# A change to a kernel

A Trainium2 kernel in raw Bass. Each change is traced through the code before it is run; then its result is given, and at the end why.

## The inputs

From the reference program:

~~~python
D_MODEL = 1024
BATCH = 1
SEQ = 256
DEPTH = 1
PLE_DIM = 256
EPS = 1e-6
GLA_HEADS = 4
GLA_DK = 128
GLA_DV = 256
GLA_QK_W = GLA_HEADS * GLA_DK
GLA_V_W = GLA_HEADS * GLA_DV
GLA_RANK = 16
GLA_TAU = 16.0
GLA_CHUNK = 64
ATT_GROUPS = ((128, 1), (512, 4), (2048, 16))
ATT_HEADS_PER_GROUP = 4
ATT_HEAD_DIM = 64
ATT_HEADS = ATT_HEADS_PER_GROUP * len(ATT_GROUPS)
ATT_W = ATT_HEADS * ATT_HEAD_DIM
ATT_OUT_W = ATT_HEADS_PER_GROUP * ATT_HEAD_DIM
ROT_DIM = ATT_HEAD_DIM // 4
ROPE_THETA = 500000.0
N_EXPERTS = 32
TOP_K = 4
D_EXPERT = D_MODEL
SWIGLU_ALPHA = 1.702
SWIGLU_LIMIT = 7.0
IN_SPLITS = (GLA_QK_W, GLA_QK_W, GLA_V_W, GLA_V_W, 2 * GLA_RANK, ATT_W, ATT_W, ATT_W, D_MODEL, D_MODEL)
IN_COLS = sum(IN_SPLITS)
kernel_name = 'hybrid_gla_dilated_moe_encoder'
_drawn_inputs = setup_inputs
def setup_inputs(seed: int = 0) -> dict:
    key = jax.random.key(seed)
    ks = jax.random.split(key, 24)
    f32 = jnp.float32
    nrm = lambda kk, shape, scale: jax.random.normal(kk, shape, f32) * scale
    gain = lambda kk, shape: 1.0 + 0.02 * jax.random.normal(kk, shape, f32)
    return {
        'x': nrm(ks[0], (BATCH, SEQ, D_MODEL), 1.0),
        'p': nrm(ks[1], (DEPTH, BATCH, SEQ, PLE_DIM), 1.0),
        'positions': jnp.tile(jnp.arange(SEQ, dtype=jnp.int32)[None, :], (BATCH, 1)),
        'norm_mix': gain(ks[2], (DEPTH, D_MODEL)),
        'w_in': nrm(ks[3], (DEPTH, D_MODEL, IN_COLS), D_MODEL ** -0.5),
        'gla_fgate_up': nrm(ks[4], (DEPTH, 2, GLA_RANK, GLA_QK_W), GLA_RANK ** -0.5),
        'gla_fgate_bias': nrm(ks[5], (DEPTH, 2, GLA_QK_W), 0.1),
        'gla_out_norm': gain(ks[6], (DEPTH, GLA_HEADS, GLA_DV)),
        'w_branch_gla': nrm(ks[7], (DEPTH, GLA_V_W, D_MODEL), GLA_V_W ** -0.5),
        'w_branch_attn': nrm(ks[8], (DEPTH, ATT_OUT_W, D_MODEL), ATT_OUT_W ** -0.5),
        'w_out': nrm(ks[9], (DEPTH, D_MODEL, D_MODEL), D_MODEL ** -0.5),
        'norm_ffn': gain(ks[10], (DEPTH, D_MODEL)),
        'router_w': nrm(ks[11], (DEPTH, D_MODEL, N_EXPERTS), D_MODEL ** -0.5),
        'router_b': nrm(ks[12], (DEPTH, N_EXPERTS), 0.01),
        'expert_w1': nrm(ks[13], (DEPTH, N_EXPERTS, D_MODEL, 2 * D_EXPERT), D_MODEL ** -0.5),
        'expert_b1': nrm(ks[14], (DEPTH, N_EXPERTS, 2 * D_EXPERT), 0.01),
        'expert_w2': nrm(ks[15], (DEPTH, N_EXPERTS, D_EXPERT, D_MODEL), D_EXPERT ** -0.5),
        'expert_b2': nrm(ks[16], (DEPTH, N_EXPERTS, D_MODEL), 0.01),
        'norm_ple': gain(ks[17], (DEPTH, D_MODEL)),
        'ple_gate_w': nrm(ks[18], (DEPTH, D_MODEL, D_MODEL), D_MODEL ** -0.5),
        'ple_proj': nrm(ks[19], (DEPTH, PLE_DIM, D_MODEL), PLE_DIM ** -0.5),
        'norm_final': gain(ks[20], (D_MODEL,)),
    }
def setup_inputs(seed=0):
    import zlib
    import numpy as np
    out = dict(_drawn_inputs(seed))
    spreads = {}
    factors = {'gla_out_norm': 3.437,
     'expert_b1': 8.0,
     'expert_b2': 8.0,
     'norm_ple': 152.118,
     'norm_final': 25.695}
    for name, (base, spread) in spreads.items():
        noise = np.random.default_rng([zlib.crc32(name.encode()), seed]).standard_normal(out[name].shape)
        drawn = base * np.exp(spread * noise) if base else spread * noise
        out[name] = jnp.asarray(drawn.astype(out[name].dtype))
    for name, factor in factors.items():
        out[name] = (out[name] * factor).astype(out[name].dtype)
    return out
~~~

## The kernel

This version passes the check below. Parts that the changes do not touch are left out, as marked.

~~~python
from contextlib import ExitStack
import math
import numpy as np
import concourse.bass as bass
from concourse import mybir
F32 = mybir.dt.float32
BF16 = mybir.dt.bfloat16
I32 = mybir.dt.int32
U32 = mybir.dt.uint32
ALU = mybir.AluOpType
ACT = mybir.ActivationFunctionType
AX = mybir.AxisListType.X
P = 128
D = 1024
SEQ = 256
NT = SEQ // P
KC = D // P
EPS = 1e-6
BANK = 512
GH, DK, DV = 4, 128, 256
RANK = 16
# ... lines 22 to 32 left out
NE, TOPK = 32, 4
CAP = 64
PAIRS = NE // 2
# ... lines 36 to 38 left out
C_Q, C_K = 0, GH * DK
C_V = C_K + GH * DK
C_R = C_V + GH * DV
C_LOW = C_R + GH * DV
# ... lines 43 to 46 left out
SLABS = [(C_LOW, 2 * RANK, True), (C_Q, 512, True), (C_K, 512, True), (C_V, 512, False), (C_V + 512, 512, False),
# ... lines 48 to 54 left out
def build(nc, x, p, positions, norm_mix, w_in, fgate_up, fgate_bias, out_norm, w_gla, w_att, w_out, norm_ffn,
          router_w, router_b, w1, b1, w2, b2, norm_ple, ple_gate_w, ple_proj, norm_final, out):
    with ExitStack() as ctx:
        def sb(name, shape, dt=F32):
            return ctx.enter_context(nc.sbuf_tensor(name, shape, dt))
        def sem(name):
            return ctx.enter_context(nc.semaphore(name))
# ... lines 62 to 64 left out
        def at(kib, n):
            return AREA[:, kib * 256:kib * 256 + n]
        def slot(i, n, base=0):
# ... lines 68 to 70 left out
        W_A = slot(0, KC * D).rearrange("p (k n) -> p k n", k=KC)
# ... lines 72 to 87 left out
        QKAT = slot(4, 12 * SEQ).rearrange("p (c s) -> p c s", s=SEQ)
        SCO = [slot(4, 768, 3072), slot(4, 768, 3840)]
        PROB = [slot(4, 768, 4608), slot(4, 768, 5376)]
        PT = slot(4, 6 * SEQ, 6144).rearrange("p (c s) -> p c s", s=SEQ)
        YAT = slot(4, 2 * SEQ, 7680).rearrange("p (c s) -> p c s", s=SEQ)
        X = at(0, 2048).rearrange("p (t d) -> p t d", t=NT)
        H = at(8, 2048).rearrange("p (t d) -> p t d", t=NT)
        HT = at(16, 2048).rearrange("p (k s) -> p k s", k=KC)
        QK_T = at(24, 2048)
        YT = at(24, 2048).rearrange("p (k s) -> p k s", k=KC)
        V = at(32, 2048).rearrange("p (t d) -> p t d", t=NT)
        R = at(40, 2048).rearrange("p (t d) -> p t d", t=NT)
        GA = at(48, 2048).rearrange("p (k s) -> p k s", k=KC)
        GB = at(56, 2048).rearrange("p (k s) -> p k s", k=KC)
        QKA = at(64, 3072).rearrange("p (t f) -> p t f", t=NT)
        VA = at(76, 1536).rearrange("p (t f) -> p t f", t=NT)
        AM = at(82, 1536).bitcast(I32).rearrange("p (t j) -> p t j", t=NT)
        W_B = at(88, 2048).rearrange("p (k n) -> p k n", k=2)
        ROTB = [at(8 + 2 * i, 384).rearrange("p (t h j) -> p t h j", t=NT, j=HALF) for i in range(4)]
# ... lines 107 to 113 stand in the diff
        GD = at(74, 512).rearrange("p (e t f) -> p e t f", e=2, t=NT)
# ... lines 115 to 124 stand in the diff
        TRI = sb("TRI", [P, P])
        MF = sb("MF", [P, CH])
        MB = sb("MB", [P, CH])
        IOS = sb("IOS", [P, CAP])
        IO32 = sb("IO32", [P, NE])
        UB = sb("UB", [NE, D])
        VEC = slot(6, P)[0:40, :]
# ... lines 132 to 137 stand in the diff
        SS = sb("SS", [P, 16])
        POSI = sb("POSI", [P, NT], I32)
        POSF = sb("POSF", [P, NT])
# ... lines 141 to 145 left out
        MX = sb("MX", [P, 4 * 8])
        LOG = sb("LOG", [P, NT, NE])
# ... lines 148 to 150 left out
        TW = sb("TW", [P, NT, 8])
        GATES = sb("GATES", [P, NT, NE])
        SEL = sb("SEL", [P, NT, NE])
        RANKS = sb("RANKS", [P, NT, NE])
        GATT = sb("GATT", [NE, SEQ])
        CNT = sb("CNT", [P, 1])
        CNTI = sb("CNTI", [P, 1], I32)
        SELT = sb("SELT", [P, NE], BF16)
        SELE = sb("SELE", [P, 2, CAP], BF16)
        SELI = sb("SELI", [P, 2, NE], I32)
        PS = ctx.enter_context(nc.psum_tensor("PS", [P, 8, BANK], F32))
        def bank(i, n=BANK, base=0):
            return PS[:, i, base:base + n]
        def pair(i):
            return PS[:, i:i + 2, :].rearrange("p b n -> p (b n)")
        dve_step, act_step, pool_step = sem("dve_step"), sem("act_step"), sem("pool_step")
        x_in = [sem("x_in0"), sem("x_in1")]
        vec_in, small_in, pos_in = sem("vec_in"), sem("small_in"), sem("pos_in")
        slab_in = [sem("slab_in0"), sem("slab_in1")]
        wa_in, wb_in, wout_in, p_in, b1_in, b2_in = (sem(n) for n in ("wa_in", "wb_in", "wout_in", "p_in", "b1_in", "b2_in"))
        wg_in, nf_in, u_in, out_written = sem("wg_in"), sem("nf_in"), sem("u_in"), sem("out_written")
        u_zero, consts, iotas = sem("u_zero"), sem("consts"), sem("iotas")
        squares, h_ready, turned, turn_read = sem("squares"), sem("h_ready"), sem("turned"), sem("turn_read")
        inv_ready, rms_ready = sem("inverse_ready"), sem("rms_ready")
        vec_turned, cols_ready = sem("vec_turned"), sem("cols_ready")
        slab_done, slab_act, slab_dve, sil = sem("slab_done"), sem("slab_emptied_act"), sem("slab_emptied_dve"), sem("r_sigmoid")
        z_done, z_read, z_abs, lse_part, g_cum = sem("z_done"), sem("z_read"), sem("z_abs"), sem("z_log"), sem("g_cum")
        diff, expd, expd_used = sem("gla_diff"), sem("gla_exp"), sem("gla_exp_used")
        qt_ready, kst_ready, scores_done, st_ready = sem("qt_ready"), sem("kst_ready"), sem("gla_scores"), sem("st_ready")
        kst_turned, kstok_ready, kv_done, state_ready = sem("kst_turned"), sem("kstok_ready"), sem("kv_done"), sem("state_ready")
        o_done, o_sq, y_ready = sem("o_done"), sem("o_squares"), sem("y_ready")
        ang_ready, trig, rotated = sem("ang_ready"), sem("trig_ready"), sem("rotated")
        qka_turned, qkat_ready = sem("qka_turned"), sem("qkat_ready")
        att_s, att_masked, att_max, att_exp, att_prob = (sem(n) for n in ("att_scores", "att_masked", "att_max", "att_exp", "att_prob"))
        att_t, pt_ready, att_o, yat_ready = sem("att_turned"), sem("pt_ready"), sem("att_out"), sem("yat_ready")
        a_done, a_used, b_done, m_ready = sem("branch_a_done"), sem("branch_a_used"), sem("branch_b_done"), sem("merged")
        mix_done, x_mixed = sem("mix_done"), sem("x_mixed")
        p_turned, ptt_ready, pp_done, pp_ready = sem("p_turned"), sem("ptt_ready"), sem("pp_done"), sem("pp_ready")
        log_done, log_read, logits_max, top_exp = sem("log_done"), sem("log_read"), sem("top_ready"), sem("top_exp")
        sel_ready, rank_done, gatt_done, gatt_ready, b2_done = (sem(n) for n in ("sel_ready", "rank_done", "gatt_done", "gatt_ready", "b2_done"))
        flag_ready, b1p_ready, b2_added = sem("flag_ready"), sem("b1p_ready"), sem("b2_added")
        land = [sem(f"w_land{s}") for s in range(WSLOTS)]
        w_used = sem("w_used")
        onehot, gd_ready, tg_done, gt_ready = sem("onehot_ready"), sem("gd_ready"), sem("gd_turned"), sem("gt_ready")
        ga_done, ht_ready, hid_done, gate_in = sem("gathered"), sem("hte_ready"), sem("hid_done"), sem("gate_ready")
# ... lines 196 to 202 stand in the diff
                count[s.name] = count.get(s.name, 0) + 1
                ins.then_inc(s, 1)
                eng.wait_ge(s, count[s.name])
            return step
        def past(eng, s, n):
            if not isinstance(n, int) or n > 0:
                eng.wait_ge(s, n)
        def runtime_pass(eng, body):
            body(0)
            eng.wait_ge(flag_ready, 1)
            most = eng.value_load(CNTI[0:1, 0:1], min_val=0, max_val=SEQ)
            with eng.If(most > CAP):
# ... lines 215 to 219 left out
        def _(eng):
            for t in range(NT):
                eng.dma_start(X[:, t, :], x[0, t * P:(t + 1) * P, :]).then_inc(x_in[t], 16)
            def load_slab(i):
                c0, w, _ = SLABS[i]
                if i >= 2:
                    eng.wait_ge(slab_done, i - 1)
                eng.dma_start(SLAB[i % 2][:, :, 0:w], w_in[0, :, c0:c0 + w].rearrange("(k p) n -> p k n", p=P)
                              ).then_inc(slab_in[i % 2], 16)
            for i in range(12):
                load_slab(i)
            eng.dma_start(W_B, w_att[0].rearrange("(k p) n -> p k n", p=P)).then_inc(wb_in, 16)
# ... lines 232 to 251 stand in the diff
                        eng.dma_start(RING[:, s, :], w1[0, e, s * P:(s + 1) * P, :]).then_inc(land[s], 16)
                    else:
                        eng.dma_start(RING[:, s, :].rearrange("p (a n) -> p a n", a=2),
                                      w2[0, e, (s - 8) * 2 * P:(s - 7) * 2 * P, :].rearrange("(a p) n -> p a n", p=P)
                                      ).then_inc(land[s], 16)
# ... lines 257 to 262 stand in the diff
                with eng.Fori(first, NE) as e:
                    for s in range(WSLOTS):
                        n = q * NE + e
                        if s == 7:
                            eng.wait_ge(hid_done, n)
                        elif s == WSLOTS - 1:
                            eng.wait_ge(oe_done, n)
# ... lines 270 to 275 stand in the diff
                eng.dma_start(out[0, t * P:(t + 1) * P, :], X[:, t, :]).then_inc(out_written, 16)
            eng.wait_ge(out_written, 16 * NT)
        @block.gpsimd
        def _(eng):
            step = steps(eng, pool_step)
            step(eng.memset(UB[:, :], 0.0), u_zero)
            step(eng.memset(IDENT[:, :], 0.0))
            step(eng.memset(ONES[:, :], 1.0))
            step(eng.memset(TRI[:, :], 1.0))
            step(eng.memset(MF[:, :], 1.0))
            step(eng.memset(MB[:, :], 1.0))
            step(eng.affine_select(out=IDENT[:, :], in_=IDENT[:, :], compare_op=ALU.not_equal, fill=1.0, base=0,
                                   pattern=[[-1, P]], channel_multiplier=1))
            step(eng.affine_select(out=TRI[:, :], in_=TRI[:, :], compare_op=ALU.is_gt, fill=0.0, base=0,
                                   pattern=[[1, P]], channel_multiplier=-1))
            for h in range(2):
                rows = slice(CH * h, CH * h + CH)
                step(eng.affine_select(out=MF[rows, :], in_=MF[rows, :], compare_op=ALU.is_ge, fill=0.0, base=0,
# ... lines 294 to 300 stand in the diff
            eng.wait_ge(b1_in, 48)
            eng.wait_ge(qka_turned, 6)
            step(eng.memset(B1P, 0.0))
            for r in range(3):
                rows = slice(32 * r, 32 * r + 32)
                for part in range(r + 1):
                    step(eng.tensor_copy(B1P[rows, :], B1S[rows, :]), b1p_ready if part == r else pool_step)
                    if part < r:
                        step(eng.tensor_tensor(B1S[rows, :], B1S[rows, :], B1P[rows, :], ALU.subtract))
        @block.scalar
# ... lines 311 to 327 stand in the diff
            for d in range(2):
                eng.dma_start(UB[RANK * d:RANK * d + RANK, 512 * d:512 * d + 512], fgate_up[0, d]).then_inc(u_in, 16)
            eng.dma_start(RW[:, :, :], router_w[0].rearrange("(k p) n -> p k n", p=P)).then_inc(small_in, 16)
            eng.dma_start(RB[:, :], router_b).then_inc(small_in, 16)
# ... lines 332 to 337 left out
            step(act(QK_T[:, 0:1024], pair(b), ACT.Copy, scale=float(DK) ** -0.5), slab_act)
            b = slab_banks(2)
            step(act(QK_T[:, 1024:2048], pair(b), ACT.Copy), slab_act)
            eng.wait_ge(z_done, 1)
            for c in range(8):
                ins = act(G_B0[:, c * SEQ:(c + 1) * SEQ], bank(4 + c // 2, SEQ, c % 2 * SEQ), ACT.Identity,
# ... lines 344 to 346 left out
            step(act(G_B1, G_B1, ACT.Exp, scale=-1.0))
# ... lines 348 to 391 left out
            def soft(h):
                for t in range(NT):
# ... lines 394 to 397 left out
                    step(act(PROB[t], SCO[t], ACT.Exp, scale=HD ** -0.5, bias=MX[:, 8 + u:9 + u],
                             accum_out=MX[:, 16 + u:17 + u]), att_exp)
            def pt_copy(h):
                for t in range(NT):
# ... lines 402 to 404 left out
                    src = PS[:, 4 + 2 * t:6 + 2 * t, :].rearrange("p b n -> p (b n)")[:, 0:768]
                    step(act(PT[:, :, t * P:(t + 1) * P], src.rearrange("p (c i) -> p c i", i=P), ACT.Copy), pt_ready)
# ... lines 407 to 412 left out
            pt_copy(1)
            soft(2)
# ... lines 415 to 428 stand in the diff
                act(SIG, GATE, ACT.Sigmoid, scale=ALPHA).then_inc(sig_ready, 1)
            def a_copy(n):
                eng.wait_ge(at_done, n)
                past(eng, oe_done, n - 1)
                act(AT, bank(5), ACT.Copy).then_inc(at_ready, 1)
            def out_copy(n):
                eng.wait_ge(oe_done, n)
                past(eng, sc_done, 2 * n - 2)
                act(OUTE, bank(4), ACT.Copy).then_inc(oe_ready, 1)
            def moe(q):
                def one(i):
# ... lines 440 to 443 left out
                    act(GT.rearrange("p e t s -> p (e t s)"), bank(4), ACT.Copy).then_inc(gt_ready, 1)
# ... lines 445 to 453 left out
            eng.wait_ge(x_final, 1)
            sum_squares(12, YJUNK, 4)
            for t in range(NT):
# ... lines 457 to 463 stand in the diff
                step(act(SS[:, 14 + t:15 + t], SS[:, 14 + t:15 + t], ACT.Sqrt), rms_ready)
        @block.vector
        def _(eng):
            step = steps(eng, dve_step)
            tt, ts, stt = eng.tensor_tensor, eng.tensor_scalar, eng.scalar_tensor_tensor
            def invert(s, n):
                step(ts(s, s, 1.0 / n, EPS, ALU.mult, ALU.add))
                step(eng.reciprocal(s, s), inv_ready)
                inverted[0] += 1
                eng.wait_ge(rms_ready, inverted[0])
            inverted = [0]
            def normed(col):
                invert(SS[:, col:col + NT], D)
                for t in range(NT):
                    step(ts(H[:, t, :], X[:, t, :], SS[:, col + t:col + t + 1], None, ALU.mult), h_ready)
            def turn_copy(use, dst, col):
                for j in range(4):
                    eng.wait_ge(turned, 4 * use + j + 1)
                    step(tt(dst[:, 2 * j:2 * j + 2, :], bank(4 + j).rearrange("p (c s) -> p c s", c=2),
                            COL[:, col + 2 * j:col + 2 * j + 2].unsqueeze(2).broadcast_to([P, 2, SEQ]), ALU.mult), turn_read)
# ... lines 484 to 486 left out
            for t in range(NT):
                eng.wait_ge(x_in[t], 16)
# ... lines 489 to 504 left out
            for v, turn in ((0, 0.25), (1, 0.0)):
                step(ts(TRN[:, v, :], ANG[:, v, :], 1 / two_pi, turn, ALU.mult, ALU.add))
            step(eng.tensor_copy(TURN_I[:, :, :], TRN[:, :, :]))
            step(eng.tensor_copy(TRN[:, :, :], TURN_I[:, :, :]))
            for c in (c1, c2, c3):
                step(stt(out=ANG[:, :, :], in0=TRN[:, :, :], scalar=-c, in1=ANG[:, :, :], op0=ALU.mult, op1=ALU.add))
            step(ts(ANG[:, 0, :], ANG[:, 0, :], math.pi / 2, None, ALU.add))
            pi_in = float(np.nextafter(np.float32(math.pi), np.float32(0)))
            step(ts(ANG[:, :, :], ANG[:, :, :], pi_in, -pi_in, ALU.min, ALU.max), ang_ready)
            eng.wait_ge(iotas, 1)
            am = AM.rearrange("p t (g j) -> p t g j", g=GROUPS)
            step(tt(IOT2, IOT, IOT, ALU.mult))
            step(ts(am[:, :, 0, :], IOT2, 64.0 * 64.0, None, ALU.is_le))
            for g, dil in ((1, 4), (2, 16)):
                step(ts(IOT2, IOT, dil - 1, None, ALU.bitwise_and))
                step(ts(am[:, :, g, :], IOT2, 0.0, None, ALU.is_equal))
            step(eng.memset(SELT[:, :], 0.0))
# ... lines 522 to 527 stand in the diff
            step(stt(out=G_B0, in0=G_B0, scalar=0.0, in1=G_B1, op0=ALU.min, op1=ALU.subtract))
            half = GH * SEQ
            step(eng.tensor_tensor_scan(G_B1[:, 0:half], RESET, G_B0[:, 0:half], 0.0, ALU.mult, ALU.add))
            step(eng.tensor_tensor_scan(G_B1[:, 2 * half - 1:half - 1:-1], RESET, G_B0[:, 2 * half - 1:half - 1:-1],
                                        0.0, ALU.mult, ALU.add), g_cum)
            def empty_to(i, dst):
                eng.wait_ge(slab_done, i + 1)
                w = SLABS[i][1]
# ... lines 536 to 539 left out
            q2 = QK_T[:, 0:half].unsqueeze(1).broadcast_to([P, 2, half])
            k2 = QK_T[:, half:2 * half].unsqueeze(1).broadcast_to([P, 2, half])
            two = lambda v: v.rearrange("p (d f) -> p d f", d=2)
            def difference(refs, sign):
                for d in range(2):
                    b = chunks(G_B1, d)
                    ref = b[:, :, refs[d]:refs[d] + 1].broadcast_to([P, GH * NCH, CH])
# ... lines 547 to 602 left out
            eng.wait_ge(o_sq, 2 * GH)
# ... lines 604 to 632 left out
            def branch_a(j):
                eng.wait_ge(a_done, j + 1)
                g = GA[:, 2 * j:2 * j + 2, :].rearrange("p c s -> p (c s)")
                step(tt(g, g, bank(j), ALU.mult), a_used)
# ... lines 637 to 644 left out
            for j in range(4):
                eng.wait_ge(b_done, j + 1)
                ga, gb = (g[:, 2 * j:2 * j + 2, :].rearrange("p c s -> p (c s)") for g in (GA, GB))
                step(tt(gb, gb, bank(j), ALU.mult))
                step(tt(ga, ga, gb, ALU.add), m_ready)
            for n in range(4):
                t, c = n // 2, n % 2
# ... lines 652 to 663 stand in the diff
            step(eng.tensor_copy(TOPF[:, :, :], TOPI[:, :, :]))
            step(ts(MX[:, 0:NT], TOP[:, :, 0], -1.0, None, ALU.mult), logits_max)
            four = [P, NT, TOPK, NE]
            hit = HITS.rearrange("p (t k e) -> p t k e", t=NT, k=TOPK)
# ... lines 668 to 685 stand in the diff
            def step1(ins):
                ins.then_inc(onehot, 1)
            def weigh(j, n):
                eng.wait_ge(onehot, n)
                for e in range(2):
                    ins = tt(GD[:, e, :, :].rearrange("p t (u s) -> p t u s", u=2),
                             ONEHOT[:, :, e, :].unsqueeze(2).broadcast_to([P, NT, 2, CAP]),
                             GATES[:, :, bass.ds(2 * j + e, 1)].unsqueeze(3).broadcast_to([P, NT, 2, CAP]), ALU.mult)
                ins.then_inc(gd_ready, 1)
            def gathered(j, n):
                eng.wait_ge(ga_done, n)
                eng.tensor_copy(SELE[:, :, :], SELT[:, bass.ds(2 * j, 2)].unsqueeze(2).broadcast_to([P, 2, CAP])
                                ).then_inc(sele_ready, 1)
                tt(HTE, pair(2).rearrange("p (k s) -> p k s", k=KC),
                   COL[:, 8:16].unsqueeze(2).broadcast_to([P, KC, 2 * CAP]), ALU.mult).then_inc(ht_ready, 1)
            def swiglu(n):
                hid = pair(0).rearrange("p (f u) -> p f u", u=2)
                eng.wait_ge(hid_done, n)
                eng.tensor_scalar(GATE, hid[:, :, 0], LIMIT, None, ALU.min).then_inc(gate_in, 1)
                ts(UP, hid[:, :, 1], LIMIT, -LIMIT, ALU.min, ALU.max).then_inc(hid_read, 1)
                eng.wait_ge(hid_read, n)
                stt(out=UP, in0=UP, scalar=1.0, in1=GATE, op0=ALU.add, op1=ALU.mult).then_inc(glu_part, 1)
# ... lines 708 to 710 left out
                tt(A, UP, SIG, ALU.mult).then_inc(a_ready, 1)
            def add_x(n, t):
                eng.wait_ge(sc_done, 2 * n - 1 + t)
                tt(X[:, t, :], X[:, t, :], pair(6), ALU.add).then_inc(x_added, 1)
            def moe(q):
                first = q * PAIRS
                if not isinstance(q, int):
                    ts(IOS[:, :], IOS[:, :], float(CAP), None, ALU.add).then_inc(ios_moved, 1)
                    eng.wait_ge(ios_moved, q)
# ... lines 720 to 735 stand in the diff
                        eng.wait_ge(ga_done, m + 1)
                        eng.wait_ge(gd_ready, m + 1)
                        choose(i + 1)
                    swiglu(2 * m + 1)
                    if not last:
                        eng.wait_ge(tg_done, m + 1)
                        weigh(i + 1, m + 2)
# ... lines 743 to 749 left out
                one(0, False)
                with eng.Fori(1, PAIRS - 1) as i:
                    one(i, False)
# ... lines 753 to 768 stand in the diff
                step(stt(out=X[:, t, :], in0=X[:, t, :], scalar=SS[:, 14 + t:15 + t], in1=NF, op0=ALU.mult, op1=ALU.mult), fin_ready)
        @block.tensor
        def _(eng):
            mm = eng.matmul
            eng.wait_ge(iotas, 1)
            eng.wait_ge(vec_in, 80)
            eng.transpose(bank(7, 40), VEC[:, :], IDENT[0:40, 0:40]).then_inc(vec_turned, 1)
            def turn(use, src):
                for j in range(4):
                    for c in range(2):
                        for t in range(NT):
                            f = (2 * j + c) * P
                            ins = eng.transpose(bank(4 + j, P, c * SEQ + t * P), src[:, t, f:f + P], IDENT[:, :])
                    ins.then_inc(turned, 1)
            eng.wait_ge(h_ready, 2)
            eng.wait_ge(cols_ready, 1)
            turn(0, H)
            def slab(i):
                c0, w, by_feature = SLABS[i]
# ... lines 788 to 804 left out
            eng.wait_ge(turn_read, 4)
# ... lines 806 to 865 left out
            eng.wait_ge(y_ready, 8)
            turn(1, R)
            eng.wait_ge(rotated, 2)
            eng.wait_ge(turn_read, 8)
# ... lines 870 to 911 left out
            def branch_a(j):
                if j % 2 == 0:
                    eng.wait_ge(slab_act, emptied(14 + j // 2)[1])
                if j == 0:
                    eng.wait_ge(wa_in, 16)
# ... lines 917 to 936 left out
            eng.wait_ge(yat_ready, AH)
            eng.wait_ge(wb_in, 16)
# ... lines 939 to 975 stand in the diff
                past(eng, ht_ready, n - 1)
                for k in range(KC):
                    for t in range(NT):
                        ins = mm(PS[:, 2 + k // 4, k % 4 * P:k % 4 * P + P], H[:, t, k * P:(k + 1) * P],
                                 ONEHOT[:, t, :, :].rearrange("p e s -> p (e s)"), start=t == 0, stop=t == NT - 1)
                ins.then_inc(ga_done, 1)
            def hidden(n, e):
                past(eng, hid_read, n - 1)
                for c in range(4):
                    h = CAP * (c // 2)
                    mm(PS[h:h + CAP, c % 2, :], SELE[:, e, :], B1P[:, c * 512:c * 512 + 512], start=True, stop=False)
                for k in range(KC):
                    eng.wait_ge(land[k], n * 16)
                    for c in (0, 2, 1, 3):
                        h = CAP * (c // 2)
                        ins = mm(PS[h:h + CAP, c % 2, :], HTE[:, k, e * CAP:(e + 1) * CAP], RING[:, k, c * 512:c * 512 + 512],
                                 start=False, stop=k == KC - 1)
                    if k < KC - 1:
                        ins.then_inc(w_used, 1)
                ins.then_inc(hid_done, 1)
            def down(n):
                eng.wait_ge(at_ready, n)
                for f in range(KC):
                    if f % 2 == 0:
                        eng.wait_ge(land[8 + f // 2], n * 16)
                    for h in range(2):
                        ins = mm(PS[CAP * h:CAP * h + CAP, 4, :], AT[:, f % 4 * P + f // 4 * CAP:f % 4 * P + f // 4 * CAP + CAP],
                                 RING[:, 8 + f // 2, f % 2 * D + h * 512:f % 2 * D + h * 512 + 512], start=f == 0, stop=f == KC - 1)
                    if f % 2 and f < KC - 1:
                        ins.then_inc(w_used, 1)
                ins.then_inc(oe_done, 1)
            def turn_a(n):
                eng.wait_ge(a_ready, n)
                past(eng, at_ready, n - 1)
                for c in range(4):
                    ins = eng.transpose(bank(5, P, c * P), A[:, c * P:(c + 1) * P], IDENT[:, :])
                ins.then_inc(at_done, 1)
# ... lines 1013 to 1037 stand in the diff
                    eng.wait_ge(ht_ready, m + 1)
                    hidden(n + 1, 0)
# ... lines 1040 to 1046 stand in the diff
                    ins.then_inc(tg_done, 1)
                    if not last:
                        gather(m + 2)
# ... lines 1050 to 1059 left out
                    scatter(n + 2, 1, 1)
                one(0, False)
                with eng.Fori(1, PAIRS - 1) as i:
# ... lines 1063 to 1081 stand in the diff
        "norm_ple", "ple_gate_w", "ple_proj", "norm_final"]
def kernel(**inputs):
    import numpy as _np
# ... lines 1085 to 1093 left out
    args.append(nc.dram_tensor("out_0", (1, SEQ, D), _mybir.dt.float32, kind="ExternalOutput").ap())
# ... lines 1095 to 1097 left out
~~~

## The check

Each version is built for the chip and then run in the instruction-level simulator with its race detector on. The run must end, and the outputs must be finite and agree with the reference within bounds. A version can fail by a data race, a semaphore race, a deadlock, NaN or inf, wrong values, a read of memory that it has not written, or a refusal by the build. The simulator fills memory that was never written with NaN and refuses most reads of bytes that still belong to an earlier tile.

## Change 1, to the kernel above

~~~diff
--- before.py
+++ after.py
@@ -107,7 +107,7 @@
         JUNK = at(16, 2048)
         YJUNK = at(8, 2048)
         W_G = at(32, KC * D).rearrange("p (k n) -> p k n", k=KC)
-        B1S = at(8, 2048)
+        B1S = at(40, 2048)
         B1P = at(64, 1024).bitcast(BF16)
         HTE = at(68, 1024).rearrange("p (k s) -> p k s", k=KC)
         GT = at(72, 512).rearrange("p (e t s) -> p e t s", e=2, t=NT)
@@ -115,10 +115,12 @@
         GATE, SIG, UP = at(76, 512), at(78, 512), at(80, 512)
         HITS = at(76, NT * TOPK * NE)
         A, AT, OUTE = at(82, 512), at(84, 512), at(86, 512)
-        PTOK = at(88, 512).rearrange("p (t d) -> p t d", t=NT)
-        PTT = at(90, 512).rearrange("p (k s) -> p k s", k=2)
+        PTOK = at(84, 512).rearrange("p (t d) -> p t d", t=NT)
+        PTT = at(86, 512).rearrange("p (k s) -> p k s", k=2)
+        PP = at(88, 2048).rearrange("p (t d) -> p t d", t=NT)
         W_P = at(24, 2048).rearrange("p (k n) -> p k n", k=2)
-        NF = at(92, 1024)
+        NF = at(24, 1024)
+        LPART = at(82, SEQ)
         ONEHOT = sb("ONEHOT", [P, NT, 2, CAP])
         IDENT = sb("IDENT", [P, P])
         ONES = sb("ONES", [P, P])
@@ -132,6 +134,8 @@
         COL = sb("COL", [P, 40])
         RW = sb("RW", [P, KC, NE])
         RB = sb("RB", [1, NE])
+        RBB = sb("RBB", [P, NE])
+        SEL4 = sb("SEL4", [P, NE])
         LOWT = sb("LOWT", [2 * RANK, SEQ])
         DEC = sb("DEC", [P, DH * NCH])
         ST = sb("ST", [P, 512])
@@ -196,7 +200,7 @@
         hid_read, glu_part, sig_ready, a_ready = sem("hid_read"), sem("glu_part"), sem("sig_ready"), sem("a_ready")
         at_done, at_ready, oe_done, oe_ready = sem("a_turned"), sem("at_ready"), sem("expert_out"), sem("oute_ready")
         sc_done, x_added, pleg_done, ple_sig = sem("scattered"), sem("x_added"), sem("ple_gate_done"), sem("ple_sig")
-        gates_ready, fin_ready, x_final, sele_ready, ios_moved = sem("gates_ready"), sem("fin_ready"), sem("x_final"), sem("sele_ready"), sem("ios_moved")
+        part_done, part_ready, gates_ready, fin_ready, x_final, sele_ready, ios_moved = sem("part_done"), sem("part_ready"), sem("gates_ready"), sem("fin_ready"), sem("x_final"), sem("sele_ready"), sem("ios_moved")
         def steps(eng, own):
             count = {}
             def step(ins, s=own):
@@ -232,20 +236,20 @@
             eng.wait_ge(z_done, 1)
             eng.dma_start(UB[:, :], b2[0]).then_inc(b2_in, 16)
             load_slab(12)
-            eng.wait_ge(o_sq, 2 * GH)
+            load_slab(13)
+            eng.wait_ge(y_ready, 8)
+            eng.dma_start(W_A, w_gla[0].rearrange("(k p) n -> p k n", p=P)).then_inc(wa_in, 16)
+            load_slab(14)
+            eng.wait_ge(turned, 8)
             for r in range(3):
                 eng.dma_start(B1S[32 * r:32 * r + 32, :], b1[0]).then_inc(b1_in, 16)
-            eng.wait_ge(y_ready, 8)
-            eng.dma_start(W_A, w_gla[0].rearrange("(k p) n -> p k n", p=P)).then_inc(wa_in, 16)
-            for i in range(13, len(SLABS)):
-                load_slab(i)
+            load_slab(15)
             eng.wait_ge(slab_done, len(SLABS))
             eng.dma_start(W_OUT, w_out[0].rearrange("(k p) n -> p k n", p=P)).then_inc(wout_in, 16)
             eng.wait_ge(a_done, 4)
             eng.dma_start(W_P, ple_proj[0].rearrange("(k p) n -> p k n", p=P)).then_inc(p_in, 16)
             eng.wait_ge(b_done, 4)
             eng.dma_start(PTOK, p[0, 0].rearrange("(t p) d -> p t d", p=P)).then_inc(p_in, 16)
-            eng.dma_start(NF, norm_final.rearrange("(a n) -> a n", a=1).to_broadcast([P, D])).then_inc(nf_in, 16)
             def load_expert(e, slots):
                 for s in slots:
                     if s < 8:
@@ -257,6 +261,7 @@
             load_expert(0, range(0, 8))
             eng.wait_ge(mix_done, 4)
             load_expert(0, range(8, WSLOTS))
+            eng.wait_ge(b1p_ready, 3)
             eng.dma_start(W_G, ple_gate_w[0].rearrange("(k p) n -> p k n", p=P)).then_inc(wg_in, 16)
             def experts(q):
                 first = 1 if isinstance(q, int) else 0
@@ -270,6 +275,8 @@
                         else:
                             eng.wait_ge(w_used, (n - 1) * (WSLOTS - 2) + (s + 1 if s < 7 else s))
                         load_expert(e, [s])
+            eng.wait_ge(pp_ready, 2)
+            eng.dma_start(NF, norm_final.rearrange("(a n) -> a n", a=1).to_broadcast([P, D])).then_inc(nf_in, 16)
             runtime_pass(eng, experts)
             for t in range(NT):
                 eng.wait_ge(fin_ready, t + 1)
@@ -294,7 +301,7 @@
                                        pattern=[[1, CH]], channel_multiplier=-1))
                 step(eng.affine_select(out=MB[rows, :], in_=MB[rows, :], compare_op=ALU.is_gt, fill=0.0, base=0,
                                        pattern=[[-1, CH]], channel_multiplier=1))
-            step(eng.iota(IOS[:, :], pattern=[[1, CAP]], base=0, channel_multiplier=0, allow_small_or_imprecise_dtypes=True))
+            step(eng.iota(IOS[:, :], pattern=[[1, CAP]], base=1, channel_multiplier=0, allow_small_or_imprecise_dtypes=True))
             step(eng.iota(IO32[:, :], pattern=[[1, NE]], base=0, channel_multiplier=0, allow_small_or_imprecise_dtypes=True))
             step(eng.iota(IOT, pattern=[[-P, NT], [1, SEQ]], base=0, channel_multiplier=-1))
             step(eng.iota(SELI[:, 0, :], pattern=[[-1, NE]], base=NE, channel_multiplier=1), iotas)
@@ -311,17 +318,19 @@
         def _(eng):
             step = steps(eng, act_step)
             act = eng.activation
-            def sum_squares(col, junk, n):
-                for t in range(NT):
-                    if n == 1:
-                        eng.wait_ge(x_in[t], 16)
+            def sum_squares(col, junk, n, ready=None):
+                step(act(MX[:, 31:32], ONES[:, 0:1], ACT.Sqrt))
+                for t in range(NT):
+                    if ready:
+                        eng.wait_ge(*ready[t])
                     step(act(junk[:, t * D:(t + 1) * D], X[:, t, :], ACT.Square, accum_out=SS[:, col + t:col + t + 1]), squares)
                 eng.wait_ge(inv_ready, n)
                 step(act(SS[:, col:col + NT], SS[:, col:col + NT], ACT.Sqrt), rms_ready)
             for i, v in enumerate((norm_mix[0], norm_ffn[0], norm_ple[0], out_norm[0].rearrange("a b -> (a b)"),
                                    fgate_bias[0].rearrange("a b -> (a b)"))):
                 eng.dma_start(VEC[8 * i:8 * i + 8, :], v.rearrange("(k p) -> k p", p=P)).then_inc(vec_in, 16)
-            sum_squares(0, JUNK, 1)
+            eng.wait_ge(iotas, 1)
+            sum_squares(0, JUNK, 1, [(x_in[t], 16) for t in range(NT)])
             with nc.allow_non_contiguous_dma(reason="256 positions"):
                 eng.dma_start(POSI[:, :], positions[0].rearrange("(t p) -> p t", p=P)).then_inc(pos_in, 16)
             eng.wait_ge(u_zero, 1)
@@ -415,14 +424,16 @@
             pt_copy(2)
             soft(3)
             pt_copy(3)
-            eng.wait_ge(x_mixed, 4)
-            sum_squares(2, JUNK, 3)
+            eng.wait_ge(p_turned, 1)
+            step(act(PTT.rearrange("p k s -> p (k s)"), bank(0), ACT.Copy), ptt_ready)
+            sum_squares(2, YJUNK, 3, [(x_mixed, 2), (x_mixed, 4)])
             eng.wait_ge(logits_max, 1)
             for t in range(NT):
                 ins = act(TW[:, t, 0:TOPK], TOP[:, t, 0:TOPK], ACT.Exp, bias=MX[:, t:t + 1], accum_out=MX[:, 2 + t:3 + t])
             step(ins, top_exp)
-            eng.wait_ge(p_turned, 1)
-            step(act(PTT.rearrange("p k s -> p (k s)"), bank(7), ACT.Copy), ptt_ready)
+            for t in range(NT):
+                eng.wait_ge(pp_done, t + 1)
+                step(act(PP[:, t, :], pair(6 * t), ACT.Copy), pp_ready)
             def sigmoid(n):
                 eng.wait_ge(gate_in, n)
                 past(eng, a_ready, n - 1)
@@ -457,7 +468,7 @@
                 for c in range(2):
                     n = 2 * t + c
                     eng.wait_ge(pleg_done, n + 1)
-                    step(act(H[:, t, c * 512:c * 512 + 512], bank(4 + n), ACT.Sigmoid), ple_sig)
+                    step(act(H[:, t, c * 512:c * 512 + 512], bank(n), ACT.Sigmoid, scale=SS[:, 12 + t:13 + t]), ple_sig)
                 eng.wait_ge(x_final, 2 + t)
                 step(act(H[:, t, :], X[:, t, :], ACT.Square, accum_out=SS[:, 14 + t:15 + t]), squares)
                 eng.wait_ge(inv_ready, 5 + t)
@@ -522,6 +533,7 @@
             step(ts(SELI[:, 1, :], SELI[:, 0, :], NE - 1, None, ALU.bitwise_and))
             for r in range(3):
                 step(ts(SELT[32 * r:32 * r + 32, :], SELI[32 * r:32 * r + 32, 1, :], 0.0, None, ALU.is_equal))
+            step(ts(SEL4[:, :], SELI[:, 1, :], 0.0, None, ALU.is_equal))
             eng.wait_ge(lse_part, 1)
             step(eng.memset(RESET, 1.0))
             step(eng.memset(RESET.rearrange("p (c i) -> p c i", i=CH)[:, :, 0], 0.0))
@@ -652,12 +664,16 @@
                 eng.wait_ge(mix_done, n + 1)
                 xv = X[:, t, c * 512:c * 512 + 512]
                 step(tt(xv, xv, bank(4 + n), ALU.add), x_mixed)
+            turn_copy(2, HT, 8)
+            eng.wait_ge(b1p_ready, 3)
             eng.wait_ge(squares, 4)
-            eng.wait_ge(b1p_ready, 3)
-            normed(2)
-            turn_copy(2, HT, 8)
+            invert(SS[:, 2:2 + NT], D)
+            eng.wait_ge(part_done, 1)
+            step(eng.tensor_copy(LPART, bank(1, SEQ)), part_ready)
+            step(eng.tensor_copy(RBB[:, :], bank(2, NE)))
             eng.wait_ge(log_done, 1)
-            step(eng.tensor_copy(LOG[:, :, :].rearrange("p t e -> p (t e)"), bank(0, NT * NE)), log_read)
+            for t in range(NT):
+                step(stt(out=LOG[:, t, :], in0=bank(3, NE, t * NE), scalar=SS[:, 2 + t:3 + t], in1=RBB[:, :], op0=ALU.mult, op1=ALU.add))
             for t in range(NT):
                 step(eng.max(TOP[:, t, :], LOG[:, t, :]))
                 step(eng.max_index(TOPI[:, t, :], TOP[:, t, :], LOG[:, t, :]))
@@ -668,18 +684,18 @@
             step(tt(hit, IO32[:, :].unsqueeze(1).unsqueeze(1).broadcast_to(four),
                     TOPF[:, :, 0:TOPK].unsqueeze(3).broadcast_to(four), ALU.is_equal))
             step(eng.reduce_sum(SEL[:, :, :], HITS.rearrange("p (t k e) -> p t e k", t=NT, k=TOPK), AX), sel_ready)
-            eng.wait_ge(top_exp, 1)
-            step(eng.reciprocal(MX[:, 4:4 + NT], MX[:, 2:2 + NT]))
-            step(tt(TW[:, :, 0:TOPK], TW[:, :, 0:TOPK], MX[:, 4:4 + NT].unsqueeze(2).broadcast_to([P, NT, TOPK]), ALU.mult))
-            step(tt(hit, hit, TW[:, :, 0:TOPK].unsqueeze(3).broadcast_to(four), ALU.mult))
-            step(eng.reduce_sum(GATES[:, :, :], HITS.rearrange("p (t k e) -> p t e k", t=NT, k=TOPK), AX), gates_ready)
             eng.wait_ge(rank_done, 1)
-            rk = RANKS[:, :, :].rearrange("p t e -> p (t e)")
-            step(ts(rk, bank(1, NT * NE), 1.0, None, ALU.add))
-            step(tt(rk, rk, SEL[:, :, :].rearrange("p t e -> p (t e)"), ALU.mult))
-            step(ts(rk, rk, -1.0, None, ALU.add))
-            step(eng.reduce_max(CNT[:, :], bank(1, NE, NT * NE), AX))
-            step(eng.tensor_copy(CNTI[:, :], CNT[:, :]), flag_ready)
+            step(stt(out=RANKS[:, :, :].rearrange("p t e -> p (t e)"), in0=bank(5, NT * NE), scalar=1.0,
+                     in1=SEL[:, :, :].rearrange("p t e -> p (t e)"), op0=ALU.add, op1=ALU.mult))
+            def weights():
+                eng.wait_ge(top_exp, 1)
+                step(eng.reciprocal(MX[:, 4:4 + NT], MX[:, 2:2 + NT]))
+                step(tt(TW[:, :, 0:TOPK], TW[:, :, 0:TOPK], MX[:, 4:4 + NT].unsqueeze(2).broadcast_to([P, NT, TOPK]), ALU.mult))
+                step(tt(hit, hit, TW[:, :, 0:TOPK].unsqueeze(3).broadcast_to(four), ALU.mult))
+                step(eng.reduce_sum(GATES[:, :, :], HITS.rearrange("p (t k e) -> p t e k", t=NT, k=TOPK), AX), gates_ready)
+                eng.wait_ge(rank_done, 2)
+                step(eng.reduce_max(CNT[:, :], bank(4, NE), AX))
+                step(eng.tensor_copy(CNTI[:, :], CNT[:, :]), flag_ready)
             def choose(j):
                 step1(tt(ONEHOT[:, :, :, :], IOS[:, :].unsqueeze(1).unsqueeze(1).broadcast_to([P, NT, 2, CAP]),
                          RANKS[:, :, bass.ds(2 * j, 2)].unsqueeze(3).broadcast_to([P, NT, 2, CAP]), ALU.is_equal))
@@ -720,16 +736,15 @@
                     eng.wait_ge(tg_done, first)
                     eng.wait_ge(gd_ready, first)
                 choose(0)
-                weigh(0, first + 1)
+                if isinstance(q, int):
+                    for t in range(NT):
+                        step(ts(H[:, t, :], X[:, t, :], SS[:, 2 + t:3 + t], None, ALU.mult), h_ready)
                 gathered(0, first + 1)
                 if isinstance(q, int):
+                    weights()
                     eng.wait_ge(gatt_done, 1)
-                    step(eng.tensor_copy(GATT[:, :], PS[0:NE, 0, 0:SEQ]), gatt_ready)
-                    for n in range(4):
-                        t, c = n // 2, n % 2
-                        eng.wait_ge(b2_done, n + 1)
-                        xv = X[:, t, c * 512:c * 512 + 512]
-                        step(tt(xv, xv, bank(4 + n), ALU.add), b2_added)
+                    step(eng.tensor_copy(GATT[:, :], PS[0:NE, 4, 0:SEQ]), gatt_ready)
+                weigh(0, first + 1)
                 def one(i, last):
                     m = first + i
                     if not last:
@@ -753,16 +768,16 @@
                 one(PAIRS - 1, True)
             runtime_pass(eng, moe)
             step(eng.memset(CNT[:, :], 0.0), x_final)
+            turn_copy(3, HT, 16)
             eng.wait_ge(squares, 6)
-            normed(12)
-            turn_copy(3, HT, 16)
+            invert(SS[:, 12:12 + NT], D)
             eng.wait_ge(nf_in, 16)
             for t in range(NT):
                 for c in range(2):
                     n = 2 * t + c
                     cols = slice(c * 512, c * 512 + 512)
                     eng.wait_ge(ple_sig, n + 1)
-                    step(tt(H[:, t, cols], H[:, t, cols], bank(n), ALU.mult))
+                    step(tt(H[:, t, cols], H[:, t, cols], PP[:, t, cols], ALU.mult))
                     step(tt(X[:, t, cols], X[:, t, cols], H[:, t, cols], ALU.add), x_final if c else dve_step)
                 eng.wait_ge(squares, 7 + t)
                 invert(SS[:, 14 + t:15 + t], D)
@@ -939,37 +954,44 @@
             for j in range(4):
                 eng.wait_ge(a_used, j + 1)
                 branch(j, W_B, YAT, 2, b_done)
+            eng.wait_ge(p_in, 32)
             eng.wait_ge(m_ready, 4)
+            for c in range(2):
+                for t in range(NT):
+                    ins = eng.transpose(bank(0, P, c * SEQ + t * P), PTOK[:, t, c * P:(c + 1) * P], IDENT[:, :])
+            ins.then_inc(p_turned, 1)
             eng.wait_ge(wout_in, 16)
             for n in range(4):
                 t, c = n // 2, n % 2
                 for k in range(KC):
                     ins = mm(bank(4 + n), GA[:, k, t * P:(t + 1) * P], W_OUT[:, k, c * 512:c * 512 + 512], start=k == 0, stop=k == KC - 1)
                 ins.then_inc(mix_done, 1)
-            eng.wait_ge(h_ready, 4)
-            turn(2, H)
-            eng.wait_ge(turn_read, 12)
+            mm(bank(2, NE), ONES[0:1, :], RB[:, :], start=True, stop=True)
+            eng.wait_ge(x_mixed, 4)
+            turn(2, X)
             eng.wait_ge(small_in, 32)
-            for t in range(NT):
-                o = bank(0, NE, t * NE)
-                for k in range(KC):
-                    mm(o, HT[:, k, t * P:(t + 1) * P], RW[:, k, :], start=k == 0, stop=False)
-                ins = mm(o, ONES[0:1, :], RB[:, :], start=False, stop=True)
+            for i in range(2):
+                for g in range(4):
+                    k = 2 * g + i
+                    eng.wait_ge(turn_read, 9 + g)
+                    ins = mm(PS[NE * g:NE * g + NE, 1, 0:SEQ], RW[:, k, :], HT[:, k, :], start=i == 0, stop=i == 1)
+            ins.then_inc(part_done, 1)
+            eng.wait_ge(part_ready, 1)
+            for t in range(NT):
+                ins = mm(bank(3, NE, t * NE), LPART[:, t * P:(t + 1) * P], SEL4[:, :], start=True, stop=True)
             ins.then_inc(log_done, 1)
-            eng.wait_ge(p_in, 32)
-            eng.wait_ge(log_read, 1)
-            for c in range(2):
-                for t in range(NT):
-                    ins = eng.transpose(bank(7, P, c * SEQ + t * P), PTOK[:, t, c * P:(c + 1) * P], IDENT[:, :])
-            ins.then_inc(p_turned, 1)
+            def embed(t):
+                for c in range(2):
+                    for k in range(2):
+                        ins = mm(bank(6 * t + c), PTT[:, k, t * P:(t + 1) * P], W_P[:, k, c * 512:c * 512 + 512], start=k == 0, stop=k == 1)
+                ins.then_inc(pp_done, 1)
+            eng.wait_ge(ptt_ready, 1)
+            embed(0)
             eng.wait_ge(sel_ready, 1)
-            for t in range(NT):
-                o = bank(1, NE, t * NE)
-                mm(o, TRI[:, :], SEL[:, t, :], start=True, stop=t == 0)
-                if t:
-                    mm(o, ONES[:, :], SEL[:, 0, :], start=False, stop=True)
-            for t in range(NT):
-                ins = mm(bank(1, NE, NT * NE), ONES[:, :], SEL[:, t, :], start=t == 0, stop=t == NT - 1)
+            mm(bank(5, NT * NE), TRI[:, :], SEL[:, :, :].rearrange("p t e -> p (t e)"), start=True, stop=False)
+            mm(bank(5, NE, NE), ONES[:, :], SEL[:, 0, :], start=False, stop=True).then_inc(rank_done, 1)
+            for t in range(NT):
+                ins = mm(bank(4, NE), ONES[:, :], SEL[:, t, :], start=t == 0, stop=t == NT - 1)
             ins.then_inc(rank_done, 1)
             def gather(n):
                 eng.wait_ge(onehot, n)
@@ -1013,25 +1035,29 @@
             def scatter(n, e, t):
                 eng.wait_ge(oe_ready, n)
                 past(eng, x_added, 2 * n - 2 + t)
+                first = isinstance(n, int) and n == 1
                 for h in range(2):
-                    ins = mm(bank(6 + h), GT[CAP * h:CAP * h + CAP, e, t, :], OUTE[CAP * h:CAP * h + CAP, :], start=True, stop=True)
+                    if first:
+                        if h == 0:
+                            eng.wait_ge(b2_in, 16)
+                        mm(bank(6 + h), GATT[:, t * P:(t + 1) * P], UB[:, h * 512:h * 512 + 512], start=True, stop=False)
+                for h in range(2):
+                    ins = mm(bank(6 + h), GT[CAP * h:CAP * h + CAP, e, t, :], OUTE[CAP * h:CAP * h + CAP, :], start=not first, stop=True)
                 ins.then_inc(sc_done, 1)
             def moe(q):
                 first = q * PAIRS
+                if isinstance(q, int):
+                    eng.wait_ge(h_ready, 4)
                 gather(first + 1)
                 if isinstance(q, int):
+                    embed(1)
                     eng.wait_ge(gates_ready, 1)
+                    eng.wait_ge(flag_ready, 1)
                     for t in range(NT):
-                        ins = eng.transpose(PS[0:NE, 0, t * P:(t + 1) * P], GATES[:, t, :], IDENT[:, :])
+                        ins = eng.transpose(PS[0:NE, 4, t * P:(t + 1) * P], GATES[:, t, :], IDENT[:, :])
                     ins.then_inc(gatt_done, 1)
-                    eng.wait_ge(gatt_ready, 1)
-                    eng.wait_ge(b2_in, 16)
-                    eng.wait_ge(ptt_ready, 1)
-                    for n in range(4):
-                        t, c = n // 2, n % 2
-                        mm(bank(4 + n), GATT[:, t * P:(t + 1) * P], UB[:, c * 512:c * 512 + 512], start=True, stop=True
-                           ).then_inc(b2_done, 1)
                     eng.wait_ge(b1p_ready, 3)
+                    eng.wait_ge(pp_ready, 2)
                 def one(i, last):
                     m = first + i
                     n = 2 * m
@@ -1040,7 +1066,7 @@
                     eng.wait_ge(gd_ready, m + 1)
                     past(eng, oe_ready, n)
                     if isinstance(m, int):
-                        eng.wait_ge(b2_added, 4)
+                        eng.wait_ge(gatt_ready, 1)
                     for e in range(2):
                         for t in range(NT):
                             ins = eng.transpose(bank(4, P, (2 * e + t) * P), GD[:, e, t, :], IDENT[:, :])
@@ -1063,19 +1089,14 @@
                     one(i, False)
                 one(PAIRS - 1, True)
             runtime_pass(eng, moe)
-            eng.wait_ge(p_in, 32)
-            for t in range(NT):
-                for c in range(2):
-                    for k in range(2):
-                        mm(bank(2 * t + c), PTT[:, k, t * P:(t + 1) * P], W_P[:, k, c * 512:c * 512 + 512], start=k == 0, stop=k == 1)
-            eng.wait_ge(h_ready, 6)
-            turn(3, H)
+            eng.wait_ge(x_final, 1)
+            turn(3, X)
             eng.wait_ge(turn_read, 16)
             eng.wait_ge(wg_in, 16)
             for n in range(4):
                 t, c = n // 2, n % 2
                 for k in range(KC):
-                    ins = mm(bank(4 + n), HT[:, k, t * P:(t + 1) * P], W_G[:, k, c * 512:c * 512 + 512], start=k == 0, stop=k == KC - 1)
+                    ins = mm(bank(n), HT[:, k, t * P:(t + 1) * P], W_G[:, k, c * 512:c * 512 + 512], start=k == 0, stop=k == KC - 1)
                 ins.then_inc(pleg_done, 1)
 _INS = ["x", "p", "positions", "norm_mix", "w_in", "gla_fgate_up", "gla_fgate_bias", "gla_out_norm", "w_branch_gla",
         "w_branch_attn", "w_out", "norm_ffn", "router_w", "router_b", "expert_w1", "expert_b1", "expert_w2", "expert_b2",
~~~

### Trace

1. Hunks in order.
 - `B1S` moves 8→40 KiB.
 - `PTOK`/`PTT` move to 84/86, `PP` is new at 88, `NF` moves to 24, `LPART` is new at 82.
 - New `RBB`, `SEL4`, `part_done`, `part_ready`.
 - Sync queue: slabs 13 to 15, `W_A` and `b1` are reordered; `NF` waits `pp_ready`; `W_G` waits `b1p_ready`.
 - `IOS` base becomes 1.
 - `sum_squares` gains a dummy Sqrt on `MX[:, 31]`. The second norm uses `YJUNK`. PTT is copied from bank 0, and PP from `pair(0)` and `pair(6)`.
 - The final sigmoid reads `bank(n)` with `scale=SS`.
 - Vector: `turn_copy(2)` precedes the norm; logits come from bank 3, ranks from bank 5, the count from bank 4; `weights()` is deferred; the b2 adds are gone.
 - Tensor: p is transposed first, the router bias goes to bank 2, router parts to bank 1; `embed`; b2 is folded into `scatter`; gates go to bank 4; `turn(3, X)`.

2. `B1S` at 40..48 KiB is `R`. Could b1 overwrite live R? The DMAs follow `wait_ge(turned, 8)`, when `turn(1, R)` has completed, and y_ready 8 precedes it. `W_G` covers 32..64 and now waits for `b1p_ready` 3, after gpsimd's last read of B1S. This closes. Where slab 15 is computed relative to `turn(1, R)` is in omitted lines; only the wait for slab 14+ in `branch_a` is printed, and that is later.

3. Area 82..96.
 - AM occupies 82..88. PTOK (84..86) is loaded after `b_done` 4, which follows the attention output.
 - PTT (86..88) is written after `p_turned`.
 - LPART (82..83) is written by vector after its own mask use.
 - `A` at 82 is first written in `swiglu(1)`, after hid_done 1, when the LPART matmuls are finished.
 - PP (88..96) replaces W_B after pp_done 1, later than every b_done matmul.
 - OUTE at 86 is first written after oe_done 1, later than `embed(1)` reading PTT.
 - NF at 24 replaces W_P after pp_ready 2, so both embeds are done.

4. ScalarE: does `MX[:, 31:32]` clobber attention statistics? The second dummy write follows `wait_ge(p_turned, 1)`, which follows m_ready 4, so attention is over. The first reads ONES after `iotas`. YJUNK at 8..16 is also H. Vector writes H only after `squares` 4, and PE reads it after h_ready 4 (2 from the first norm, 2 now).

5. PSUM by bank.
 - Bank 0: p transposes follow m_ready 4. ACT reads it, and `embed(0)` waits ptt_ready.
 - Bank 1: router parts follow m_ready. Vector's copy gives part_ready, which PE awaits before `embed(0)`.
 - Banks 4..7: mix results are read before x_mixed 4, then `turn(2)`; waits 9+g reach 12, so all four are free before ranks (5), count (4) and `embed(1)` (6, 7).
 - Banks 2 and 3: RBB and LOG are read before `choose(0)` gives onehot 1, which `gather(1)` awaits.
 - Bank 4: the gate transposes wait flag_ready 1, after `reduce_max`; the GD transposes wait gatt_ready 1.
 - Banks 0, 1, 6, 7: pp_ready 2 precedes `hidden(1, 0)`.

6. Router arithmetic. g=0..3, i=0 gives k=0,2,4,6; i=1 gives k=1,3,5,7. Outputs are partitions 32g..32g+31 of bank 1, one start per quadrant; the Trainium skill's PSUM page keeps groups in different quadrants independent. `SEL4` is 1 where (32+p−e)&31 = 0, so it sums the four blocks. Scaling by `SS[:, 2+t]` and adding `RBB` restores the normalised logits. This is right.

7. Ranks: one start over 64 columns, then an accumulation into columns 32..63. `(rank+1)*SEL` gives 0 for unselected, against IOS 1..64; later passes add 64. `reduce_max` keeps the same count. No mismatch.

8. b2: for n=1 and t=0, then t=1, PE starts banks 6 and 7 with GATT·UB, then adds the expert with start=False. Each token block gets b2 once. `b2_in` 16 is awaited.

9. Deadlock at the first pass: vector `choose(0)` → H writes → h_ready 4 → PE `gather(1)` → ga_done → `gathered` → `weights` waits top_exp, which ACT signals before its pp_done waits. PE `embed(1)` → gates_ready → flag_ready → gatt. Sync waits pp_ready 2 before expert 1, while expert 0 is already queued. There is no cycle.

10. Tail: `turn(3, X)` waits x_final 1. COL 16 scales HT, and the sigmoid's `scale` supplies the reciprocal RMS. Squares write YJUNK after x_final. The gate matmuls use banks 0..3, whose last readers precede x_final. x_final 2+t still matches.

11. The moved bias matmul: who orders its operands?
 `mm(bank(2, NE), ONES[0:1, :], RB[:, :], start=True, stop=True)`
 `eng.wait_ge(x_mixed, 4)`
 `turn(2, X)`
 `eng.wait_ge(small_in, 32)`
 RB is written by `eng.dma_start(RB[:, :], router_b).then_inc(small_in, 16)` on the ACT queue. RW supplies the other 16, so 32 is the full count, and it is awaited only after this matmul. The old bias matmul came after that wait.

12. Does another wait cover RB? Before the matmul PE waits p_in 32, m_ready 4, wout_in 16, x_mixed-independent items and the earlier slab semaphores. p_in and wout_in belong to sync-queue DMAs. ACT semaphores prove that ACT issued the RB DMA, not that it landed. The Trainium skill's DMA page states that completion is not FIFO per issuing engine, and that a reader must await the full completion count. No printed line other than PE's own waits on small_in. An earlier wait could stand only in omitted lines; none is assumed.

13. Correcting the list in step 12: x_mixed is not awaited before this matmul at all, and x_mixed would not order RB either. The access pair is the DMA write of RB against the PE read of RB. In time the DMA, issued near the start, will almost surely have landed, so values should be right. The ordering is nonetheless missing on every schedule.

14. Weighing: steps 2 to 10 close on printed waits. The one open access is PE's read of `RB` ahead of `small_in` 32. The forecast is that the race detector reports an unordered DMA write and matmul read before any wrong value appears; the remaining doubt is an omitted earlier wait.

Verdict before the run: it fails with a data race (chance of passing: 19 in 100).

### Result

The version failed with a data race.

~~~text
RaceCondition: Single-core race (core 0)
READ(RB) without proper synchronization with prior op WRITE(RB) that updates small_in to 32, but this READ only waited on small_in >= 0. The prior op is SDMA packets on HWDGE queue of Activation (qActDynamicHW) engines 0 (#9 on engine 0).
Prior Instruction I-435 : ACT DMACopy out=[dt.float32@RB_set:[[32, 1], [1, 32]]] in=[dt.float32@in_router_b_set:[[32, 1], [1, 32]]] queue=qActDynamicHW mode=Copy oob_is_err=True cce_op=AluOpType.bypass single_packet=False ant_dge_precooked=True  update:S[small_in]+=16
Current Instruction I-2616 :  PE Matmult out=[dt.float32@PS_set+1024:[[4096, 128], [1, 32]]] in=[dt.float32@RB_set:[[32, 1], [1, 32]], dt.float32@ONES_set:[[128, 1], [1, 128]]] start_tensor_calc=True stop_tensor_calc=True tile_size=(32, 128) tile_position=(0, 0) 
~~~

## Trying a fix

Step 11 found it: the message pairs I-435, the RB load raising `small_in` to 32, with I-2616, the bias matmul at `small_in >= 0`. The wait must stand before that matmul; RW's readers follow it, so one moved wait covers both loads.

~~~diff
--- before.py
+++ after.py
@@ -967,8 +967,8 @@
                     ins = mm(bank(4 + n), GA[:, k, t * P:(t + 1) * P], W_OUT[:, k, c * 512:c * 512 + 512], start=k == 0, stop=k == KC - 1)
                 ins.then_inc(mix_done, 1)
+            eng.wait_ge(small_in, 32)
             mm(bank(2, NE), ONES[0:1, :], RB[:, :], start=True, stop=True)
             eng.wait_ge(x_mixed, 4)
             turn(2, X)
-            eng.wait_ge(small_in, 32)
             for i in range(2):
                 for g in range(4):
~~~

The RB and RW loads each add 16, so 32 means that both have landed before the first reader. ScalarE queues them early and their issue needs nothing from this point of TensorE, so the moved wait closes no cycle. No count or address changes. The remaining doubt is a fault that this one hid, in the later `embed`, `weights` or `scatter` code, where PSUM banks and area slots are reused; the printed waits there appear to close. Chance of passing: 82 in 100.

The patched version passed the check.

The run showed no fault that the check looks for, though the patched version was not run on a chip. The patch cures the race and keeps the whole change; it gives up only a start of `turn(2, X)` before `small_in` 32.

## Why change 1 failed

The Trainium skill's DMA page decides it: data is known to have landed only at the full semaphore count, so progress of the issuing engine is no substitute. Before the change the bias matmul stood in the logits loop behind the `small_in` wait, which protected it. A chip has the same unordered read, so a stale bias could enter the logits; no run shows wrong values.

The trace in hindsight. The forecast was right. Step 11 decided it, and step 12 excluded cover from ACT's progress and from other DMAs. Step 12's slip over `x_mixed` is corrected in step 13. The remaining doubt, an earlier `small_in` wait in omitted PE lines, is settled by the message's count of 0. Step 2 left slab 15's place to omitted lines, yet `load_slab(15)` is printed after `eng.wait_ge(turned, 8)`, so its data cannot arrive before `turn(1, R)` is done. Step 13's claim that the load "will almost surely have landed" is a guess that no run tests. The patched version's pass fits steps 2 to 10 as a whole but proves none of them alone. Step 14 claims too much in saying that steps 2 to 10 close on printed waits: step 2 leans on left-out lines, and step 8 rests on `scatter` calls of which only `scatter(n + 2, 1, 1)` is printed.

To carry over. When an instruction is hoisted earlier on its queue, list the DMA-loaded operands it reads and check that each one's full-count wait on that engine, or an ordering through another engine that took that wait, still stands before it; here the old wait stayed behind with the router matmuls.
